# A change to a kernel

A Trainium2 kernel in raw Bass. Each change is traced through the code before it is run; then its result is given, and at the end why.

## The inputs

From the reference program:

~~~python
D_MODEL = 1024
BATCH = 1
SEQ = 512
DEPTH = 2
GRID_W = 64
CTX_LEN = 256
HA = 4
DA = 64
HB = 8
NOPE_B = 64
ROPE_B = 32
V_B = 64
Q_RANK = 256
KV_RANK = 128
HC = 8
KVC = 2
G_C = HC // KVC
DC = 64
WINDOW = 128
BRANCH_W = 512
N_BRANCH = 3
Q_BLOCK = 128
D_FF = 2816
CONV_W = 3
ROPE_BASE = 10000.0
EPS = 1e-6
NEG_INF = -1e30
N_MOD = 6
MLA_SCALE = (NOPE_B + ROPE_B) ** -0.5
IN_WIDTHS = (HA * 2 * DA, HA * 2 * DA, HA * 2 * DA, Q_RANK, KV_RANK, ROPE_B, HC * DC, KVC * DC, KVC * DC)
IN_SPLITS = tuple(int(v) for v in np.cumsum(IN_WIDTHS)[:-1])
N_IN = int(sum(IN_WIDTHS))
MIX_WIDTH = D_MODEL
SSD_HEADS = 8
SSD_HEAD_DIM = 64
SSD_INNER = SSD_HEADS * SSD_HEAD_DIM
SSD_GROUPS = 2
SSD_STATE = 128
SSD_CONV = 4
SSD_CHUNK = 256
SSD_XBC = SSD_INNER + 2 * SSD_GROUPS * SSD_STATE
SC_HEADS = 4
SC_HEAD_DIM = 64
SC_WIDTH = SC_HEADS * SC_HEAD_DIM
SC_CONV = 3
NSA_HEADS = 4
NSA_HEAD_DIM = 64
NSA_WIDTH = NSA_HEADS * NSA_HEAD_DIM
NSA_KV = NSA_HEAD_DIM
CMP_BLOCK = 32
NEG = -1e30
def setup_inputs(seed=0):
    out = dict(first_inputs(seed))
    for name, value in second_inputs(seed + 1).items():
        if name != "x":
            out[name + "_2"] = value
    return out
def setup_inputs(seed=0):
    import zlib
    import numpy as np
    out = dict(_drawn_inputs(seed))
    spreads = {}
    factors = {'g_norm1': 8.0,
     'lam': 5.02,
     'g_diff': 8.0,
     'g_cq': 8.0,
     'g_ckv': 8.0,
     'sink': 8.0,
     'b_gate': 8.0,
     'g_norm2': 3.742,
     'conv_b': 3.916,
     'ssd_d_2': 5.028,
     'ssd_norm_w_2': 3.178,
     'cmp_k_pos_2': 64.0,
     'cmp_v_pos_2': 29.553,
     'ffn_norm_w_2': 3.112,
     'ffn_conv_b_2': 3.179,
     'final_norm_w_2': 8.738,
     'cmp_k_w1_2': 3.162,
     'cmp_k_w2_2': 3.18}
    for name, (base, spread) in spreads.items():
        noise = np.random.default_rng([zlib.crc32(name.encode()), seed]).standard_normal(out[name].shape)
        drawn = base * np.exp(spread * noise) if base else spread * noise
        out[name] = jnp.asarray(drawn.astype(out[name].dtype))
    for name, factor in factors.items():
        out[name] = (out[name] * factor).astype(out[name].dtype)
    return out
~~~

## The kernel

This version passes the check below. Parts that the changes do not touch are left out, as marked.

~~~python
from contextlib import ExitStack, nullcontext
import numpy as np
import concourse.bass as bass
from concourse import mybir
F32 = mybir.dt.float32
F32R = mybir.dt.float32r
ALU = mybir.AluOpType
ACT = mybir.ActivationFunctionType
AX = mybir.AxisListType
P = 128
D = 1024
KT = D // P
LAT, CTX = 512, 256
T = CTX + LAT
LATC, CTXC = (CTX, T), (0, CTX)
# ... lines 16 to 24 left out
BANK = 512
class Signal:
    def __init__(self, sem):
        self.sem, self.base = sem, 0
# ... lines 29 to 49 left out
class Core:
    def __init__(self, nc, ctx, inp, out, sources, small_at, tables_at):
# ... lines 52 to 58 left out
        self.probs = with_ctx.sbuf("probs", P, 4, T)
# ... lines 60 to 68 left out
        self.psum = ctx.enter_context(nc.psum_tensor("banks", [P, 8, BANK], F32))
        self.signals = {}
        def signal(name):
            self.signals[name] = Signal(ctx.enter_context(nc.semaphore(name)))
            return self.signals[name]
# ... lines 74 to 87 left out
        self.inverse_ready = signal("inverse_ready")
# ... lines 89 to 94 left out
        self.scores_ready = signal("scores_ready")
        self.max_ready = signal("max_ready")
        self.exp_ready = signal("exp_ready")
        self.probs_ready = signal("probs_ready")
        self.probs_turned = signal("probs_turned")
        self.turned_copied = signal("turned_copied")
        self.output_ready = signal("output_ready")
        self.output_stored = signal("output_stored")
# ... lines 103 to 107 left out
        self.column_ready = signal("column_ready")
# ... lines 109 to 137 left out
        self.square_weights = signal("square_weights")
        self.weighted_ready = signal("weighted_ready")
        self.weighted_added = signal("weighted_added")
# ... lines 141 to 146 stand in the diff
        if name in ("ones", "ident"):
            return self.basics[:, int(name == "ident"), :]
        at, width = self.tables_at[name]
        return self.tables[:, at:at + width]
    def vec(self, name):
        at, width = self.small_at[name]
# ... lines 153 to 166 left out
    def ends(self, **raised):
        for name, n in raised.items():
            self.signals[name].stage_ends(n)
# ... lines 170 to 174 left out
        def _(sp):
            for target, name in ((k.small[:, :], "small"), (k.cond, "cond"), (lams, "lam"),
                                 (k.basics[:, :, :], "basics")):
                sp.dma_start(target, k.inp[name]).then_inc(k.prep_loaded.sem, 16)
            sp.wait_ge(*k.prep_loaded(4 * 16))
            sp.dma_start(k.stream[:, :, :], k.inp["tokens"]).then_inc(k.tokens_loaded.sem, 16)
            for n in range(ADA_PRODUCTS):
                sp.dma_start(k.product_panels[:, n * D:(n + 1) * D], k.ada_sources[n]).then_inc(k.product_panels_landed.sem, 16)
        @block.gpsimd
        def _(pool):
            for n in range(ADA_RING):
                pool.dma_start(k.ada_ring[:, n, :], k.ada_sources[ADA_PRODUCTS + n]).then_inc(k.ada_landed[n], 16)
# ... lines 187 to 216 left out
        def _(act):
            act.wait_ge(*k.prep_loaded(4 * 16))
            act.activation(k.vec("cond"), k.vec("cond"), ACT.Silu)
            act.activation(k.cond, k.cond, ACT.Silu)
            act.wait_ge(*k.prep_vector(5))
            act.activation(k.scalars[:, 4:8], k.scalars[:, 0:4], ACT.Exp).then_inc(k.prep_scalar.sem, 1)
    k.ends(prep_loaded=64, prep_vector=12, prep_scalar=1, taps_added=16, hidden_ready=16,
           product_stored=16, gate_product=16)
def modulation_tile(k, dve, n, ring_at, done, slots):
    l, tile = divmod(n, 48)
    dve.wait_ge(k.ada_landed[ring_at % ADA_RING], 16 * (ring_at // ADA_RING + 1))
    for s in range(modulated_streams(n)):
        if done >= slots:
            dve.wait_ge(*k.modulated(done - slots + 1))
        at = D * (done % slots)
# ... lines 232 to 245 left out
        at = n - ADA_PRODUCTS
# ... lines 247 to 251 left out
    at = 8 + 24 * which
# ... lines 253 to 255 left out
def norm(k, groups, dim, ranges, split=None, modulation=None, summed=False, ahead=0, block=None, epsilon=12):
# ... lines 257 to 260 left out
    before = [sum(len(ranges_of[h]) for h in range(g)) for g in range(len(groups) + 1)]
# ... lines 262 to 264 left out
    def sums(g, s):
# ... lines 266 to 270 left out
        def _(pool):
            subtract_ahead(k, pool, min(ahead, 1))
# ... lines 273 to 308 left out
        def _(pe):
            n = 0
            for g, group in enumerate(() if summed else groups):
                if g >= 2:
                    pe.wait_ge(*k.deviation_ready(before[g - 1]))
                for i in range(len(group)):
                    pe.wait_ge(*k.squares_ready(n + 1))
                    for s, (a, b, _) in enumerate(ranges_of[g]):
                        last = pe.matmul(k.psum[:, sums(g, s), 0:b - a], k.table("ones"),
                                         k.probs[:, n % 2, a:b], start=(i == 0), stop=(i == len(group) - 1))
                    last.then_inc(k.squares_summed.sem, 1)
                    n += 1
# ... lines 321 to 355 left out
    k.ends(squares_ready=squares, squares_summed=squares, deviation_ready=before[-1],
           inverse_ready=before[-1], scaled_ready=tiles_before[-1],
           high_ready=len(flat) if split else 0, low_ready=len(flat) if split and not going_on else 0,
           normed_ready=len(flat) if going_on else 0,
           gains_ready=1 if modulation else 0)
# ... lines 361 to 368 left out
def split_tiles(k, block, sources, highs, lows, panel_split=False):
    @block.scalar
    def _(act):
        if not panel_split:
            split_ahead(k, act, 1)
        for source, high in zip(sources, highs):
            act.activation(high, source, ACT.Copy).then_inc(k.high_ready.sem, 1)
    @block.vector
    def _(dve):
        if not panel_split:
            split_low(k, dve, k.next_panel, 0, KT * P, k.high_ready(1))
        for n, (source, high, low) in enumerate(zip(sources, highs, lows)):
            dve.wait_ge(*k.high_ready(n + 2))
            dve.tensor_tensor(low, source, high.bitcast(F32), ALU.subtract).then_inc(k.normed_ready.sem, 1)
    k.ends(high_ready=len(sources), normed_ready=len(sources))
# ... lines 384 to 404 left out
def split_parts(k, n0, r, at, width=P):
# ... lines 406 to 408 left out
LATENT_KV, ROPE_KEY, WINDOW_VALUES = 2, 3, 17
ROTATED = range(ROPE_KEY, WINDOW_VALUES)
def project_inputs(k, l, context, mixed, highs, lows, keys, values, latents, window_keys, window_values):
# ... lines 412 to 414 left out
    columns = [LATC, CTXC]
# ... lines 416 to 428 left out
    def table(q):
        return "32" if q == ROPE_KEY else "64"
# ... lines 431 to 537 left out
        def _(pool):
            if ada:
                load_modulations(k, pool, ADA_PRODUCTS, ada - ADA_PRODUCTS, ADA_RING)
            split_low(k, pool, n0, 0, KT * P, k.high_ready(1))
            for q in ROTATED:
                i = q - ROPE_KEY
                pool.wait_ge(*stored(q))
                if i == 0:
                    pool.wait_ge(*k.constants_loaded(16))
                else:
                    pool.wait_ge(*k.roped(i))
                pool.tensor_tensor(k.probs[:, 0, 0:LAT], targets[q][:, CTX:T], k.table(f"cos_{table(q)}"),
                                   ALU.mult).then_inc(k.cosine_part.sem, 1)
# ... lines 551 to 706 left out
    k.ends(constants_loaded=16, squares_ready=squared + 3, squares_summed=squared + 2, deviation_ready=2 + latent_sums,
           inverse_ready=2 + latent_sums, scaled_ready=2 * KT + 2 * len(queried) + 2, rounded_ready=2 * KT,
# ... lines 709 to 713 left out
        k.ends(modulated=k.rows_done, tokens_loaded=16, product_panels_landed=16 * ADA_PRODUCTS, modulation_products=1,
               modulation_rows=2, rows_copied=2)
def project_latents(k, l, context, mixed, keys, values, latents, rope_queries, rope_moved, squares):
    nc = k.nc
    n0 = k.take_panels(2)
    columns = [LATC, CTXC]
    queried = columns if context else columns[:1]
    inverse = k.head_inverse
    scratch = k.turned
# ... lines 723 to 731 left out
    with nc.Block() as block:
        @block.sync
        def _(sp):
# ... lines 735 to 738 left out
            for m in range(2):
                sp.wait_ge(*k.roped(m + 1))
                for at in range(0, P, 32):
                    sp.dma_start(rope_moved[at:at + 32, m, :], rope_queries[at ^ 32:(at ^ 32) + 32, m, CTX:T]).then_inc(
# ... lines 743 to 801 left out
        def _(pool):
            for m in range(2):
                pool.wait_ge(*k.product_stored(m + 1))
                pool.tensor_tensor(scratch[:, 2 * m, 0:LAT], rope_queries[:, m, CTX:T], k.table("cos_32"),
                                   ALU.mult).then_inc(k.cosine_part.sem, 1)
        @block.scalar
        def _(act):
            act.activation(inverse[:, :], squares[:, :], ACT.Sqrt, bias=k.scalars[:, 12:13],
                           scale=1.0 / P).then_inc(k.deviation_ready.sem, 1)
            for q, (_, _, job_columns, target) in enumerate(jobs):
                act.wait_ge(*k.product_ready(q + 1))
                for s, (a, b) in enumerate(job_columns):
                    last = act.activation(target[:, a:b], bank(q, s), ACT.Copy, scale=96 ** -0.5 if q < 6 else 1.0)
                last.then_inc(k.product_stored.sem, 1)
            for t in range(TOKENS):
                q = TILES + t
                act.wait_ge(*k.product_ready(q + 1))
                act.activation(values[:, t, :], k.psum[:, 2 * (q % 2), :], ACT.Copy).then_inc(k.product_stored.sem, 1)
        @block.vector
        def _(dve):
            def spread(h):
                at = 6 * h
                view = k.probs[:, h, :].rearrange("p (a b) -> p a b", b=P)
                ident = k.table("ident").unsqueeze(1).to_broadcast([P, 6, P])
                dve.tensor_tensor(view, ident, inverse[:, at:at + 6].unsqueeze(2).to_broadcast([P, 6, P]),
                                  ALU.mult).then_inc(k.diagonal_ready.sem, 1)
# ... lines 828 to 835 left out
            def store_head(h):
                dve.wait_ge(*k.head_turned(h + 1))
                for s, (a, b) in enumerate(queried):
                    dve.tensor_scalar(mixed[:, h, a:b], k.psum[:, 6 + s, 0:b - a], gain, None, ALU.mult).then_inc(
                        k.head_stored.sem, 1)
            dve.wait_ge(*k.deviation_ready(1))
            dve.reciprocal(inverse[:, :], inverse[:, :]).then_inc(k.inverse_ready.sem, 1)
            dve.wait_ge(*k.inverse_ready(1))
            for h in range(4):
                spread(h)
            rotate(0)
            store_head(0)
            rotate(1)
            for h in range(1, 4):
                store_head(h)
# ... lines 851 to 857 stand in the diff
    per = 1 if combined else 2
    slots = len(turned)
# ... lines 860 to 865 stand in the diff
    def probs(m):
        return tiles[m % 6][:, 0:steps[m // 2]["keys"]]
    def scores(m, keys):
# ... lines 869 to 879 stand in the diff
                for j in range(2):
                    if t >= 1:
                        pe.wait_ge(*k.max_ready(2 * t + j - 1))
                parts = len(steps[t]["maps"][0])
                for i in range(parts):
                    for j in range(2):
                        a, b, stationary, moving, begins, ends = steps[t]["maps"][j][i]
                        last = pe.matmul(scores(j, T)[:, a:b], stationary, moving, start=begins, stop=ends)
                        if i == parts - 1:
# ... lines 889 to 900 stand in the diff
                pe.wait_ge(*k.turned_copied(per * (t + 1)))
                if step["first"] and groups[t] >= 2:
                    pe.wait_ge(*k.output_stored(groups[t] - 1))
                parts = chunks(step)
                for c, size in parts:
                    for j in range(per):
                        weights = turned[(per * t + j) % slots][0:size, c * P:(c + 1) * P]
                        operands = (weights, step["values"][0][c]) if combined else (step["values"][j][c], weights)
                        out = result(t) if combined else result(t)[64 * j:64 * j + 64, :]
                        last = pe.matmul(out, *operands, start=(step["first"] and c == 0),
                                         stop=(step["last"] and c == len(parts) - 1))
                last.then_inc(k.output_ready.sem, 1)
# ... lines 913 to 922 left out
        def _(dve):
# ... lines 924 to 929 left out
            def maximum(t, j):
                m, step = 2 * t + j, steps[t]
                bias, sink = one(biases, m), step["sink"]
# ... lines 933 to 938 stand in the diff
            def normalise(t, j):
                m, step = 2 * t + j, steps[t]
                p, total, inverse = probs(m), one(sums, m), one(inverses, m)
                dve.wait_ge(*k.exp_ready(m + 1))
                if step["sink"] is not None:
                    link(dve.tensor_tensor(total, total, one(sinks, m), ALU.add))
                if step["keep"] is not None:
                    link(dve.scalar_tensor_tensor(p, p, 1.0, step["keep"], ALU.mult, ALU.mult, accum_out=total))
                    link(dve.tensor_scalar(total, total, 1e-20, None, ALU.max))
                if combined and t >= 3:
                    dve.wait_ge(*k.output_stored(t - 2))
                link(dve.reciprocal(inverse, total))
                if combined and j == 1:
# ... lines 952 to 954 left out
                    dve.scalar_tensor_tensor(first, p, inverse, first, ALU.mult, ALU.add).then_inc(
                        k.probs_ready.sem, 1)
                elif combined:
                    pass
                elif step["gate"] is not None:
                    dve.tensor_scalar(p, p, inverse, step["gate"][j], ALU.mult, ALU.mult).then_inc(
# ... lines 961 to 976 stand in the diff
                sources, highs, lows, gain, inverse = beside
                if 0 <= t - 2 < 4:
                    dve.scalar_tensor_tensor(sources[t - 2], sources[t - 2], gain[:, t - 2:t - 1], inverse, ALU.mult,
# ... lines 980 to 986 left out
            for t in range(U + behind + 1):
                if behind == 1:
                    normalise_both(t - 1)
                if t < U:
                    maximum(t, 0)
                    maximum(t, 1)
                if behind == 2:
# ... lines 994 to 999 stand in the diff
        @block.scalar
        def _(act):
            def exponential(t, j):
# ... lines 1003 to 1009 stand in the diff
            def copy(t, j):
                n, rows, width = per * t + j, min(P, steps[t]["keys"]), len(chunks(steps[t])) * P
                act.wait_ge(*k.probs_turned(n + 1))
                if n >= slots:
                    act.wait_ge(*k.output_ready((n - slots) // per + 1))
                act.activation(turned[n % slots][0:rows, 0:width], turning()[0:rows, 0:width],
                               ACT.Copy).then_inc(k.turned_copied.sem, 1)
            def square(t):
                act.wait_ge(*k.output_stored(t + 1))
                if t >= 12:
                    act.wait_ge(*k.squares_ready(t - 11))
                act.activation(scratch[:, t % 12, :], steps[t]["out"], ACT.Square,
                               accum_out=steps[t]["square"]).then_inc(k.squares_ready.sem, 1)
            def round_beside(t):
# ... lines 1024 to 1026 left out
                if 0 <= t - 5 < len(sources):
                    if t - 5 < 4:
                        act.wait_ge(*k.scaled_ready(t - 4))
                    act.activation(highs[t - 5], sources[t - 5], ACT.Copy).then_inc(k.rounded_ready.sem, 1)
            for t in range(U + behind):
                if t >= behind:
                    copy(t - behind, 0)
                if t < U:
# ... lines 1035 to 1041 stand in the diff
                if beside is not None:
                    round_beside(t)
                if scratch is not None and t >= 4:
# ... lines 1045 to 1051 stand in the diff
           normed_ready=0 if beside is None else len(beside[0]))
def merge(k, block, l, mixed, highs, lows, merged, context, ada):
    nc, count = k.nc, 24
    @block.scalar
    def _(act):
        split_ahead(k, act, 1)
        if ada:
            act.wait_ge(*k.prep_loaded(16))
            act.activation(k.cond, k.cond, ACT.Silu).then_inc(k.prep_scalar.sem, 1)
    @block.gpsimd
    def _(pool):
        if ada:
            load_modulations(k, pool, ADA_FIRST, ada)
# ... lines 1065 to 1068 left out
    width, gate_width = 12 * P, KT * P
    bias = k.vec(f"b_gate{l}")
    regions = [(0, LATC)] + ([(1, CTXC)] if context else [])
    before = (-2, 0, 1, 3, 5, 6)
# ... lines 1073 to 1078 left out
    def _(sp):
        if ada:
            sp.dma_start(k.cond, k.inp["cond"]).then_inc(k.prep_loaded.sem, 16)
        with sp.Fori(0, count // 2 - 1) as i:
            for r in range(2):
                sp.wait_ge(*k.product_ready(i * (2 * R) + (r + 1) * R))
                sp.dma_start(k.ring[:, (n0 + r) % RING, 0:width], array[i * 2 + r + 2]).then_inc(
                    k.panel_landed[(n0 + r) % RING], 16)
        for j in (count - 2, count - 1):
            sp.wait_ge(*k.product_ready(R * (j + 1)))
            k.load_panel(sp, n0 + j + RING)
    @block.tensor
    def _(pe):
        with pe.Fori(0, count // 6) as i:
            for q in range(6):
# ... lines 1094 to 1096 left out
                for region, (a, b) in regions:
                    gate, part = banks(q, region)
# ... lines 1099 to 1107 left out
    def _(act):
        for n in range(count):
            i, q = divmod(n, 6)
            if n + 1 < count:
                split_high(k, act, n0, n + 1, gate_width, k.product_ready(R * n) if n else None)
            for region, (a, b) in regions:
                act.wait_ge(*k.product_ready(n * R + region + 1))
                act.wait_ge(*k.gate_product(i * (10 * R) + before[q] * R))
                act.activation(k.probs[:, q % 2, a:b], banks(q, region)[0], ACT.Sigmoid,
                               bias=bias[:, q % 3 * KT + n // 3:q % 3 * KT + n // 3 + 1]).then_inc(
                                   k.gates_ready.sem, 1)
    @block.vector
    def _(dve):
# ... lines 1121 to 1127 left out
        def body(i, final):
            step = 0
            for q in range(6):
# ... lines 1131 to 1135 left out
                for region, (a, b) in regions:
# ... lines 1137 to 1143 left out
                    dve.wait_ge(*k.gate_product(i * (10 * R) + step))
# ... lines 1145 to 1147 left out
                    dve.wait_ge(*k.gate_product(i * (10 * R) + step))
# ... lines 1149 to 1166 left out
    k.ends(product_ready=R * count, gates_ready=R * count, gate_product=R * 40, high_ready=count,
           low_ready=count, modulated=k.modulated_count, prep_loaded=16 if ada else 0,
           prep_scalar=1 if ada else 0)
def merge_in_parts(k, block, l, mixed, part_highs, part_lows, highs, lows, merged):
# ... lines 1171 to 1173 left out
    width = 12 * P
# ... lines 1175 to 1179 left out
    def _(sp):
        with sp.Fori(0, count // 2 - 1) as i:
            for r in range(2):
                sp.wait_ge(*k.low_ready(i * 2 + (r + 1)))
                sp.dma_start(k.ring[:, (n0 + r) % RING, 0:width], array[i * 2 + r + 2]).then_inc(
                    k.panel_landed[(n0 + r) % RING], 16)
        for j in (count - 2, count - 1):
            sp.wait_ge(*k.low_ready(j + 1))
            k.load_panel(sp, n0 + j + RING)
    @block.tensor
    def _(pe):
        for branch in range(3):
            with pe.Fori(0, KT // 2) as i:
                for r in range(2):
                    n = branch * KT + r
                    gate, part = banks(r)
# ... lines 1196 to 1247 left out
    k.ends(product_ready=count, gates_ready=count, gate_product=2 * count, high_ready=count,
           low_ready=count, rounded_ready=12, normed_ready=12)
def add_product(k, highs, lows, kt, halves, regions, scale, squares, block, gains=None, weighted=None):
    nc, tiles = k.nc, KT
# ... lines 1252 to 1256 left out
    per, body_tiles = kt // halves, 2
# ... lines 1258 to 1263 left out
    width = per * P
# ... lines 1265 to 1269 left out
    def _(sp):
        with sp.Fori(0, total - 1) as i:
            for r in range(RING):
                sp.wait_ge(*k.low_ready(i * RING + (r + 1)))
                sp.dma_start(k.ring[:, (n0 + r) % RING, 0:width], array[i * RING + (r + RING)]).then_inc(
                    k.panel_landed[(n0 + r) % RING], 16)
        for j in range(count - RING, count):
            sp.wait_ge(*k.low_ready(j + 1))
            k.load_panel(sp, n0 + j + RING)
# ... lines 1279 to 1397 left out
    k.ends(product_ready=count, product_stored=R * tiles, high_ready=count, low_ready=count,
           squares_ready=tiles if squares else 0, squares_added=tiles - 2 if squares else 0,
           square_weights=0 if gains is None else 4, weighted_ready=0 if gains is None else tiles,
           weighted_added=0 if gains is None else tiles - 2)
def split_unscaled(k, block, gain, highs, lows, inverse, epsilon=12, inverted=True):
    first, width = k.next_panel, KT * P
    x = k.stream[:, :, CTX:T]
    @block.scalar
    def _(act):
        split_high(k, act, first, 0, width, None)
        for c in range(KT):
            act.activation(highs[:, c, :], x[:, c, :], ACT.Copy, scale=gain[:, c:c + 1]).then_inc(
                k.rounded_ready.sem, 1)
            if c == 3:
                split_high(k, act, first, 1, width, None)
        act.activation(inverse, k.psum[:, SQUARES_BANK, 0:LAT], ACT.Sqrt, bias=k.scalars[:, epsilon:epsilon + 1],
                       scale=1.0 / D).then_inc(k.deviation_ready.sem, 1)
    @block.vector
    def _(dve):
        split_low(k, dve, first, 0, width, k.high_ready(1))
        for c in range(KT):
            dve.wait_ge(*k.rounded_ready(c + 1))
            dve.scalar_tensor_tensor(lows[:, c, :], x[:, c, :], gain[:, c:c + 1], highs[:, c, :].bitcast(F32),
                                     ALU.mult, ALU.subtract).then_inc(k.normed_ready.sem, 1)
            if c == 4:
                split_low(k, dve, first, 1, width, k.high_ready(2))
        if inverted:
            dve.wait_ge(*k.deviation_ready(1))
            dve.reciprocal(inverse, inverse).then_inc(k.inverse_ready.sem, 1)
            dve.wait_ge(*k.inverse_ready(1))
    k.ahead = 2
    k.ends(rounded_ready=KT, normed_ready=KT, deviation_ready=1, inverse_ready=1 if inverted else 0)
def ffn_up(k, block, highs, lows, hidden_highs, hidden_lows, n, weights, biases, causal, late=None):
# ... lines 1431 to 1435 left out
    width = KT * P
# ... lines 1437 to 1447 left out
    def _(sp):
        with sp.Fori(0, count // 2 - 1) as i:
            for r in range(2):
                sp.wait_ge(*k.low_ready(i * 2 + (r + 1)))
                sp.dma_start(k.ring[:, (n0 + r) % RING, 0:width], array[i * 2 + (r + 2)]).then_inc(
                    k.panel_landed[(n0 + r) % RING], 16)
        for j in range(2 * (count // 2 - 1), count):
            sp.wait_ge(*k.low_ready(j + 1))
            k.load_panel(sp, n0 + j + RING)
# ... lines 1457 to 1596 left out
    k.ends(product_ready=count, high_ready=count, low_ready=count, centre_ready=count,
           taps_added=2 * count, gated_ready=FF_TILES + shared, hidden_ready=FF_TILES + shared,
           shifted_ready=FF_TILES, roped=FF_TILES, scaled_ready=count if shared else 0)
def feed_forward(k, columns, stream, normalise, conv, scale, causal, squares, gain=None, following=None):
# ... lines 1601 to 1626 left out
    def _(pool):
        subtract_ahead(k, pool, 1)
    @block.scalar
    def _(act):
        for s, (a, b) in enumerate((LATC, CTXC)):
            act.activation(k.probs[:, 2, a:b], k.psum[:, SQUARES_BANK + s, 0:b - a], ACT.Sqrt,
                           bias=k.scalars[:, 12:13], scale=1.0 / D).then_inc(k.deviation_ready.sem, 1)
        split_ahead(k, act, ahead)
        for q, (c, s, a, b) in enumerate(units):
            act.wait_ge(*k.scaled_ready(q + 1))
            act.activation(highs[:, c, a:b], target[:, c, a:b], ACT.Identity, bias=shift(c, s)).then_inc(
                k.high_ready.sem, 1)
# ... lines 1639 to 1662 left out
    k.ends(deviation_ready=2, inverse_ready=2, scaled_ready=len(units), high_ready=len(units),
           normed_ready=len(units), gains_ready=1)
# ... lines 1665 to 1667 left out
def both_streams(k, l, block, highs, lows, hidden_highs, hidden_lows, weights, biases, scale):
# ... lines 1669 to 1687 left out
        phase, at = divmod(f, HALF_TILES)
# ... lines 1689 to 1693 left out
        phase, at = divmod(f, HALF_TILES)
# ... lines 1695 to 1698 left out
    def _(sp):
        for j in range(total):
            sp.wait_ge(*k.low_ready(j + 1))
            k.load_panel(sp, n0 + j + RING)
# ... lines 1703 to 1778 left out
    def _(pool):
        for m in range(1, KT - 1):
            pool.wait_ge(*k.squares_ready(m + 1))
            if m >= 2:
                pool.wait_ge(*k.squares_added(m - 1))
            pool.tensor_tensor(k.probs[:, 2, :], k.probs[:, 2, :], k.probs[:, m % 2, :], ALU.add).then_inc(
                k.squares_added.sem, 1)
    @block.scalar
    def _(act):
# ... lines 1788 to 1795 left out
        def high_hidden(f):
            act.wait_ge(*k.hidden_ready(f + 1))
            act.activation(hidden_highs[:, f % HALF_TILES, :], buffer(f, 0), ACT.Copy).then_inc(
# ... lines 1799 to 1813 left out
        def square(t):
# ... lines 1815 to 1874 left out
    k.ends(product_ready=2 * phase_products, high_ready=total, low_ready=total, centre_ready=4 * FF_TILES,
           taps_added=8 * FF_TILES, gated_ready=FF_TILES, hidden_ready=FF_TILES, shifted_ready=FF_TILES,
           roped=FF_TILES, product_stored=4 * KT, squares_ready=KT, squares_added=KT - 2)
# ... lines 1878 to 1884 left out
            with ExitStack() as inner:
                norm_streams(k, l, block, Scope(k, inner).sbuf("normed", P, KT, T), highs, lows, units)
            hidden = [scope.sbuf(f"hidden_{part}", P, HALF_TILES, T, dtype=F32R) for part in ("high", "low")]
            both_streams(k, l, block, highs, lows, *hidden, *conv, k.mods[:, l, 40:48, :])
# ... lines 1889 to 1896 stand in the diff
            for at in range(a, b, BANK)]
def first_model_layer(k, l):
    context = l < DEPTH - 1
    ada = 2 * 48 - ADA_FIRST if l == 0 else 0
    with ExitStack() as outer:
        scope = Scope(k, outer)
        mixed = scope.sbuf("mixed", P, 12, T)
# ... lines 1904 to 1929 left out
    for stream, columns in enumerate(() if context else (LATC,)):
# ... lines 1931 to 1936 left out
def mix_branches(k, l, scope, mixed, highs, lows, context):
    window_keys = scope.sbuf("window_keys", P, T)
    window_values = scope.sbuf("window_values", P, 6, P)
    keys = scope.sbuf("keys", P, 4, T)
    values = scope.sbuf("values", P, 6, 512)
    latents = scope.sbuf("latents", P, 4, T)
# ... lines 1943 to 1947 left out
        k.scratch = keys.rearrange("p a b -> p (a b)")
# ... lines 1949 to 1955 left out
    k.turned = scope.sbuf("probs_turned", P, 4, T)
    turned = [k.turned[:, s, :] for s in range(4)]
    q_tiles = [(CTX + P * i, T) for i in range(4)] + ([(P * i, CTX) for i in range(2)] if context else [])
    halves = [slice(64 * j, 64 * j + 64) for j in range(2)]
    steps = []
    for h in range(4):
        for at, end in q_tiles:
            maps = [segments(mixed[rows, h, at:at + P], keys[rows, h, :], 0, end) for rows in halves]
            steps.append(step(maps, end, [[values[:, c, P * h:P * h + P] for c in range(end // P)]],
                              mixed[:, h, at:at + P], mask=k.scalars[:, 14:15].to_broadcast([P, end]),
                              subtract=k.scalars[:, 8 + l:9 + l],
                              square=squares[:, 6 * h + at // P:6 * h + at // P + 1]))
    attention(k, steps, turned[0:2], turned[2:4], scratch=rope_queries.rearrange("p a b -> p (a b)").rearrange("p (a b) -> p a b", b=P))
    project_latents(k, l, context, mixed, keys, values, latents, rope_queries, rope_moved, squares)
    steps = []
    for pair in range(4):
        for at, end in q_tiles:
            maps = []
            for j, rows in enumerate(halves):
                turn, beside = (slice(64 * j + 32 * x, 64 * j + 32 * x + 32) for x in (pair % 2, 1 - pair % 2))
                rotary = segments(rope_queries[turn, pair // 2, at:at + P], latents[turn, 3, :], 0, min(end, BANK),
                                  begins=False)
                if end > BANK:
                    rotary.append((BANK, end, rope_moved[beside, pair // 2, at - CTX:at - CTX + P],
                                   latents[beside, 3, BANK:end], False, True))
                maps.append(segments(mixed[rows, 4 + pair, at:at + P], keys[rows, pair, :], 0, end, ends=False) + rotary)
            steps.append(step(maps, end, [[values[:, c, 128 * pair + 64 * j:128 * pair + 64 * j + 64]
                                           for c in range(end // P)] for j in range(2)],
                              mixed[:, 4 + pair, at:at + P], mask=k.scalars[:, 14:15].to_broadcast([P, end])))
# ... lines 1985 to 1990 stand in the diff
            tokens = ([1 + n] if n > 0 else []) + [0, 1, 2 + n] + ([3 + n] if n < 3 else [])
            width = P * len(tokens)
            mask = wide[:, 0 if n > 0 else P:5 * P if n < 3 else 4 * P]
            maps = []
            for rows in halves:
                query = mixed[rows, 8 + r, at:at + P]
                near = [(P * (1 + n), P)] if n > 0 else []
                near += [(0, CTX), (at, min(2, 4 - n) * P)]
                parts, place = [], 0
                for source, size in near:
                    for part in ((BANK - place, size - BANK + place) if place < BANK < place + size else (size,)):
                        parts.append((place, place + part, query, window_keys[rows, source:source + part], True, True))
# ... lines 2003 to 2015 stand in the diff
WITH_HEADS = 5 + CONVOLVED
LAST_JOB = WITH_HEADS + 11
def second_branches(k, l, tile, highs, lows, gain, epsilon, inverse):
    nc = k.nc
    mixed = tile[:, 0:8, :]
# ... lines 2021 to 2024 left out
    columns, gates = tile[:, 34, 0:64], tile[:, 34, 64:112]
    hid, hid_rows = tile[:, 34, 112:176], tile[0:64, 34, 176:304]
    cmp_keys, cmp_values = tile[:, 34, 304:335], tile[0:31, 34, 336:400]
    both, q, ks, kw = tile[:, 35, :], tile[:, 36:38, :], tile[:, 38, :], tile[:, 39, :]
    values = tile[:, 33, :].rearrange("p (a b) -> p a b", b=P)
# ... lines 2030 to 2045 left out
    def turned(r):
# ... lines 2047 to 2051 left out
    with nc.Block() as block:
        split_unscaled(k, block, gain, highs, lows, inverse, epsilon, inverted=False)
# ... lines 2054 to 2056 left out
        def _(sp):
            for panel in range(LAST_JOB + 1):
                sp.wait_ge(*k.low_ready(panel + 1))
                k.load_panel(sp, n0 + panel + RING)
                if panel == WITH_HEADS + HEADS:
                    sp.wait_ge(*k.output_ready(4 * HEADS))
                    for part in range(4):
                        sp.dma_start(cmp_weights[:, part, :], k.inp[f"cmp2_{l}"][part]).then_inc(
                            k.blocks_landed.sem, 16)
        @block.tensor
        def _(pe):
# ... lines 2068 to 2097 left out
            def products_of_group(g):
                pe.wait_ge(*k.gated_ready(CONVOLVED))
                for j in range(4):
                    n = 4 * g + j
                    pe.wait_ge(*(k.turned_copied(n - 3) if g else k.column_ready(j + 1)))
                    pe.matmul(k.psum[:, 3 + j, j * P:LAT], b_tiles[:, g, j * P:(j + 1) * P],
                              c_tiles[:, g, j * P:LAT], start=True, stop=True).then_inc(k.matrix_ready.sem, 1)
            def spread_total(h):
                if h >= 2:
                    pe.wait_ge(*k.decay_argument(4 * (h - 1)))
                else:
                    pe.wait_ge(*k.turned_copied(8))
                pe.matmul(select_bank(h), k.table("select")[0:8, h * P:(h + 1) * P], total, start=True,
                          stop=True).then_inc(k.scores_ready.sem, 1)
            def weigh_head(h):
                rows = slice(64 * (h % 2), 64 * (h % 2) + 64)
                if h >= 4 and h % 2 == 0:
                    pe.wait_ge(*k.output_stored(h - 3))
                for j in range(4):
                    n = 4 * h + j
                    pe.wait_ge(*k.weights_ready(n + 1))
                    pe.matmul(pair_bank(h // 2)[rows, j * P:LAT], xdt[:, j, 64 * h:64 * h + 64],
                              k.probs[:, n % 4, j * P:LAT], start=(j == 0), stop=(j == 3)).then_inc(
                                  k.output_ready.sem, 1)
            def swap(r):
                pe.wait_ge(*turned(r))
                if r >= 1:
                    pe.wait_ge(*k.sine_part(r))
                pe.matmul(k.psum[:, 7, 0:LAT], k.table("swap_64"), turns[r][0], start=True, stop=True).then_inc(
# ... lines 2127 to 2136 left out
            def turn_blocks():
                pe.wait_ge(*k.block_gated(1))
                pe.transpose(k.psum[:, 4, 0:64], hid_rows, k.table("ident")[0:64, 0:64]).then_inc(
# ... lines 2140 to 2289 left out
                pool.tensor_tensor(view, view, k.table("keep"), ALU.mult).then_inc(k.pool_link.sem, 1)
# ... lines 2291 to 2463 left out
    k.ends(product_ready=jobs, product_scaled=jobs, product_stored=jobs - CONVOLVED, high_ready=jobs, low_ready=jobs,
           centre_ready=CONVOLVED, taps_added=3 * CONVOLVED, gated_ready=CONVOLVED, steps_value=3, steps_argument=3,
           steps_turned=2, steps_stored=2, swapped_ready=4, column_ready=4, matrix_ready=8, turned_copied=8,
           pool_link=8, scores_ready=HEADS, decay_argument=N, decay_ready=N, weights_ready=N, output_ready=N,
           output_stored=8, rope_swapped=5, cosine_part=5, sine_part=5, roped=5, blocks_landed=64, blocks_gathered=5,
           block_product=3, block_gated=2, squares_ready=4, squares_summed=1, deviation_ready=1, inverse_ready=2,
# ... lines 2470 to 2497 left out
        def _(sp):
            sp.dma_start(target, k.inp[name]).then_inc(k.constants_loaded.sem, 16)
# ... lines 2500 to 2523 left out
        def _(sp):
            for c in range(KT):
                sp.wait_ge(*k.scaled_ready(c + 1 - KT))
                sp.dma_start(out[:, c, :], k.stream[:, c, CTX:T]).then_inc(k.result_stored.sem, 16)
            sp.wait_ge(*k.result_stored(16 * KT))
# ... lines 2529 to 2710 left out
~~~

## The check

Each version is built for the chip and then run in the instruction-level simulator with its race detector on. The run must end, and the outputs must be finite and agree with the reference within bounds. A version can fail by a data race, a semaphore race, a deadlock, NaN or inf, wrong values, a read of memory that it has not written, or a refusal by the build. The simulator fills memory that was never written with NaN and refuses most reads of bytes that still belong to an earlier tile.

## Change 1, to the kernel above

~~~diff
--- before.py
+++ after.py
@@ -141,6 +141,7 @@
         self.root_ready = signal("root_ready")
         self.gain_applied = signal("gain_applied")
         self.stream_scaled = signal("stream_scaled")
+        self.inverse_widened = signal("inverse_widened")
         self.ada_landed = [ctx.enter_context(nc.semaphore(f"modulation_panel_landed_{s}")) for s in range(ADA_RING)]
         self.panel_landed = [ctx.enter_context(nc.semaphore(f"panel_landed_{s}")) for s in range(RING)]
     def table(self, name):
@@ -851,7 +852,7 @@
     k.ends(deviation_ready=1, inverse_ready=1, product_ready=TILES + TOKENS, product_stored=TILES + TOKENS,
            diagonal_ready=4, head_turned=4, head_stored=4 * len(queried), roped=2, halves_moved=128, rope_swapped=2, cosine_part=2, sine_part=2,
            constants_loaded=16)
-def attention(k, steps, turned, spare, scratch=None, one_behind=False, beside=None):
+def attention(k, steps, turned, spare, scratch=None, one_behind=False, beside=None, scaled_late=False):
     nc = k.nc
     U = len(steps)
     combined = steps[0]["subtract"] is not None
@@ -860,6 +861,10 @@
     groups = [sum(step["last"] for step in steps[:t]) for t in range(U)]
     behind = 1 if one_behind else 2
     sums, biases, sinks, inverses = (k.scalars[:, 32 + 6 * i:38 + 6 * i] for i in range(4))
+    spare_pair = None
+    if scaled_late:
+        spare_pair = spare
+        spare = [spare_pair[:, s, :] for s in range(2)]
     tiles = [k.probs[:, s, :] for s in range(4)] + spare
     def one(columns, m):
         return columns[:, m % 6:m % 6 + 1]
@@ -869,11 +874,30 @@
         return k.psum[:, 2 * (m % 2):2 * (m % 2) + 2, :].rearrange("p a b -> p (a b)")[:, 0:keys]
     def turning():
         return k.psum[:, 4:6, :].rearrange("p a b -> p (a b)")
+    def pair_columns(columns, t):
+        return columns[:, 2 * t % 6:2 * t % 6 + 2]
+    def sink_places(t):
+        keys = steps[t]["keys"]
+        pair = k.probs[:, 2 * t % 6:2 * t % 6 + 2, :] if 2 * t % 6 < 4 else spare_pair
+        return pair[:, :, keys:keys + 1].rearrange("p a b -> p (a b)")
+    def widened(t):
+        return turned[2 * t % slots][:, T - P:T]
+    def spread(t):
+        return turned[(2 * t + 1) % slots][:, steps[t]["keys"]:steps[t]["keys"] + P]
     def chunks(step):
         return [(c, min(P, step["keys"] - c * P)) for c in range((step["keys"] + P - 1) // P)]
     def result(t):
         return k.psum[:, 6 + groups[t] % 2, 0:P]
     with nc.Block() as block:
+        @block.gpsimd
+        def _(pool):
+            for t in range(U if scaled_late else 0):
+                pool.wait_ge(*k.inverse_ready(t + 1))
+                if t >= 2:
+                    pool.wait_ge(*k.probs_turned(2 * (t - 1)))
+                pool.tensor_copy(widened(t).rearrange("p (a b) -> p a b", a=2),
+                                 pair_columns(inverses, t).unsqueeze(2).to_broadcast([P, 2, P // 2])).then_inc(
+                                     k.inverse_widened.sem, 1)
         @block.tensor
         def _(pe):
             def score(t):
@@ -889,12 +913,15 @@
                             last.then_inc(k.scores_ready.sem, 1)
             def turn(t, j):
                 n = per * t + j
-                pe.wait_ge(*k.probs_ready(n + 1))
+                pe.wait_ge(*(k.exp_ready(n + 1) if scaled_late else k.probs_ready(n + 1)))
                 if n >= 1:
                     pe.wait_ge(*k.turned_copied(n))
                 for c, size in chunks(steps[t]):
                     last = pe.transpose(turning()[0:size, c * P:(c + 1) * P],
                                         probs(2 * t + j)[:, c * P:c * P + size], k.table("ident"))
+                if scaled_late and j == 1:
+                    pe.wait_ge(*k.inverse_widened(t + 1))
+                    last = pe.transpose(turning()[:, steps[t]["keys"]:steps[t]["keys"] + P], widened(t), k.table("ident"))
                 last.then_inc(k.probs_turned.sem, 1)
             def weigh(t):
                 step = steps[t]
@@ -933,6 +960,10 @@
                 dve.wait_ge(*k.scores_ready(m + 1))
                 if t >= 3:
                     dve.wait_ge(*k.probs_turned(per * (t - 3) + min(j, per - 1) + 1))
+                if scaled_late and j == 0:
+                    if t >= 3:
+                        dve.wait_ge(*k.probs_turned(per * (t - 3) + 2))
+                    dve.tensor_copy(sink_places(t), step["negated"]).then_inc(k.column_ready.sem, 1)
                 dve.tensor_tensor_reduce(probs(m), scores(m, step["keys"]), step["mask"], -1.0,
                                          3e38 if sink is None else sink[j][1], ALU.add, ALU.min,
                                          accum_out=bias).then_inc(k.max_ready.sem, 1)
@@ -961,16 +992,32 @@
                         k.probs_ready.sem, 1)
                 else:
                     dve.tensor_scalar(p, p, inverse, None, ALU.mult).then_inc(k.probs_ready.sem, 1)
+            def invert_both(t):
+                dve.wait_ge(*k.exp_ready(2 * t + 2))
+                if t >= 3:
+                    dve.wait_ge(*k.inverse_widened(t - 2))
+                dve.reciprocal(pair_columns(inverses, t), pair_columns(sums, t)).then_inc(k.inverse_ready.sem, 1)
+            def copy_second(t):
+                n, width = 2 * t + 1, steps[t]["keys"] + P
+                dve.wait_ge(*k.probs_turned(n + 1))
+                if n >= slots:
+                    dve.wait_ge(*k.output_ready((n - slots) // per + 1))
+                    dve.wait_ge(*k.output_stored((n - slots) // per + 1))
+                dve.tensor_copy(turned[n % slots][:, 0:width], turning()[:, 0:width]).then_inc(k.turned_copied.sem, 1)
             def store(t):
                 if steps[t]["last"]:
                     dve.wait_ge(*k.output_ready(t + 1))
-                    if combined:
+                    if scaled_late:
+                        copied = dve.tensor_tensor(steps[t]["out"], result(t), spread(t), ALU.mult)
+                    elif combined:
                         copied = dve.tensor_scalar(steps[t]["out"], result(t), one(inverses, 2 * t), None, ALU.mult)
                     else:
                         copied = dve.tensor_copy(steps[t]["out"], result(t))
                     copied.then_inc(k.output_stored.sem, 1)
             def normalise_both(t):
-                if 0 <= t < U:
+                if 0 <= t < U and scaled_late:
+                    invert_both(t)
+                elif 0 <= t < U:
                     normalise(t, 0)
                     normalise(t, 1)
             def split_beside(t):
@@ -994,6 +1041,8 @@
                     normalise_both(t - 1)
                 if t > behind:
                     store(t - behind - 1)
+                if scaled_late and behind <= t < U + behind:
+                    copy_second(t - behind)
                 if beside is not None:
                     split_beside(t)
             k.linked = linked
@@ -1003,7 +1052,12 @@
                 m, step = 2 * t + j, steps[t]
                 p, bias = probs(m), one(biases, m)
                 act.wait_ge(*k.max_ready(m + 1))
-                if step["sink"] is not None:
+                if scaled_late:
+                    act.wait_ge(*k.column_ready(t + 1))
+                    if t >= 3:
+                        act.wait_ge(*k.inverse_ready(t - 2))
+                    p = tiles[m % 6][:, 0:step["keys"] + 1]
+                elif step["sink"] is not None:
                     act.activation(one(sinks, m), step["sink"][j][0], ACT.Exp, bias=bias)
                 act.activation(p, p, ACT.Exp, bias=bias, scale=-1.0, accum_out=one(sums, m)).then_inc(
                     k.exp_ready.sem, 1)
@@ -1035,7 +1089,7 @@
                     exponential(t, 0)
                     if behind == 1:
                         exponential(t, 1)
-                if t >= behind and per == 2:
+                if t >= behind and per == 2 and not scaled_late:
                     copy(t - behind, 1)
                 if t < U and behind == 2:
                     exponential(t, 1)
@@ -1045,7 +1099,8 @@
                     square(t - 4)
             for t in range(U - 2, U) if scratch is not None else ():
                 square(t)
-    k.ends(scores_ready=2 * U, max_ready=2 * U, exp_ready=2 * U, probs_ready=per * U, probs_turned=per * U,
+    k.ends(scores_ready=2 * U, max_ready=2 * U, exp_ready=2 * U, probs_ready=0 if scaled_late else per * U,
+           probs_turned=per * U, inverse_ready=U if scaled_late else 0, column_ready=U if scaled_late else 0, inverse_widened=U if scaled_late else 0,
            turned_copied=per * U, output_ready=U, output_stored=sum(step["last"] for step in steps),
            vector_link=k.linked, squares_ready=0 if scratch is None else U,
            scaled_ready=0 if beside is None else 4, rounded_ready=0 if beside is None else len(beside[0]),
@@ -1889,8 +1944,8 @@
 def take_split_ring(k, scope, width=SPLIT_SLOT):
     k.splits = [scope.sbuf(f"split_{part}", P, RING, width, dtype=F32R) for part in ("high", "low")]
 def step(maps, keys, values, out, mask=None, keep=None, sink=None, gate=None, subtract=None, first=True,
-         last=True, square=None):
-    return dict(maps=maps, keys=keys, values=values, out=out, mask=mask, keep=keep, sink=sink, gate=gate,
+         last=True, square=None, negated=None):
+    return dict(negated=negated, maps=maps, keys=keys, values=values, out=out, mask=mask, keep=keep, sink=sink, gate=gate,
                 subtract=subtract, first=first, last=last, square=square)
 def segments(query, keys, a, b, begins=True, ends=True):
     return [(at - a, min(at + BANK, b) - a, query, keys[:, at:min(at + BANK, b)], begins, ends)
@@ -1985,6 +2040,7 @@
     attention(k, steps, turned, [latents[:, 0, :], latents[:, 1, :]], one_behind=True)
     steps, wide = [], k.tables[:, 0:5 * P]
     for r in range(4):
+        negated = k.scalars[:, 16 + 8 * l + r:21 + 8 * l + r:4]
         sink = [(k.vec(f"sink{l}")[:, h:h + 1], k.scalars[:, 16 + 8 * l + h:17 + 8 * l + h]) for h in (r, 4 + r)]
         for n in range(4):
             at = CTX + P * n
@@ -2003,13 +2059,14 @@
                         place, source = place + part, source + part
                 maps.append(parts)
             steps.append(step(maps, width, [[window_values[:, t, rows] for t in tokens] for rows in halves],
-                              mixed[:, 8 + r, at:at + P], mask=mask, sink=sink))
+                              mixed[:, 8 + r, at:at + P], mask=mask, sink=sink, negated=negated))
         for n in range(2 if context else 0):
             at = P * n
             maps = [segments(mixed[rows, 8 + r, at:at + P], window_keys[rows, :], 0, CTX) for rows in halves]
             steps.append(step(maps, CTX, [[window_values[:, t, rows] for t in range(2)] for rows in halves],
-                              mixed[:, 8 + r, at:at + P], mask=k.scalars[:, 14:15].to_broadcast([P, CTX]), sink=sink))
-    attention(k, steps, turned, [latents[:, 0, :], latents[:, 1, :]])
+                              mixed[:, 8 + r, at:at + P], mask=k.scalars[:, 14:15].to_broadcast([P, CTX]), sink=sink,
+                              negated=negated))
+    attention(k, steps, turned, latents[:, 0:2, :], scaled_late=True)
 CONVOLVED = 8
 GATED = range(1 + CONVOLVED, 5 + CONVOLVED)
 HEADS = 8
~~~

### Trace

1. Hunks in order.
 - A signal `inverse_widened` is added.
 - `attention` gains `scaled_late`; `spare` becomes a [P,2,T] pair, and the list is rebuilt from it.
 - Helpers: `pair_columns`, `sink_places` (column `keys` of two probability tiles), `widened` (columns 640:768 of `turned[2t%4]`), `spread` (columns keys:keys+128 of `turned[(2t+1)%4]`).
 - A Pool loop broadcasts the inverses.
 - `turn` waits for `exp_ready` and adds a transpose into `turning()` (banks 4, 5).
 - `maximum` copies the negated sinks.
 - `invert_both`, `copy_second` and a multiplying `store` are added on VectorE.
 - `exponential` covers keys+1 columns; the second ScalarE copy is dropped.
 - `k.ends` totals change; `step` gains `negated`; the window steps use all of this.

2. Shapes. Window steps have 4 or 5 tokens, so `keys` is 512 or 640; context steps have 256. The sink column is at 512, 640 or 256, below T=768. `widened` is 640:768. `spread` ends at 640, 768 or 384. In `turning()` (1024 columns) the extra transpose lands at 512:640 or 640:768 in bank 5, or 256:384 in bank 4. No single transpose crosses a bank, as the Trainium skill's PSUM page requires of a matmul output.

3. Is the algebra right? `maximum` stores -(score+mask) and takes the minimum together with `sink[j][1]`, which is scalars column 16+8l+h, the negated sink. `exp(-p+bias)` on the sink column then gives exp(sink-max), and `accum_out` includes it, as the removed `total + sinks` did. `negated` is `16+8l+r : 21+8l+r : 4`, columns 16+8l+r and 20+8l+r, which match h=r and 4+r; for l=1, r=3 these are 27 and 31. `widened` holds inverse j in columns 64j..64j+63; transposed, row d carries the inverse of head d//64 for each query. `result(t)` has head j on rows 64j. The product is the same quotient, applied late. The bias includes the sink, so every exponential is at most about 1 and the sum is positive.

4. Probability slots. The pair starts at 2t%6 = 0, 2, 4; 4 selects `spare_pair`, whose rows are the same `latents` slices as `tiles[4:6]`. At t=3 the sink copy touches both tiles of step 0. Could tile 1 still be in use? `dve.wait_ge(*k.probs_turned(per * (t - 3) + 2))` asks for 2, the second turn of step 0. A sink column at 512 inside an older 640-wide tile is covered too. The reduce that follows writes 0:keys, disjoint from the column. ScalarE waits for `max_ready(m + 1)` and `column_ready(t + 1)` before reading both.

5. Sums and inverses. At t=3 the exponential rewrites sums 0:2; `inverse_ready(t - 2)` is 1, the reciprocal of step 0. `invert_both(3)` rewrites inverses 0:2 after `inverse_widened(1)`, the Pool read of step 0. It reads sums after `exp_ready(2t+2)`. Biases: the second maximum at t=3 waits for a turn of step 0, and that turn waited on the exponential that read the bias. No `vector_link` chain is needed, since the reciprocal has no VectorE producer.

6. Pool. At t=2 it rewrites `turned[0][:, 640:768]` after `probs_turned(2)`, the last transpose of step 0; at t=10 it waits for 18, the second turn of step 8. ScalarE's `copy(t, 0)` writes that slot only up to column 640, and `weigh` reads only chunks below 640, so neither touches the region. Operands are SBUF on both sides, [P,2,64] each. GpSimd touches no PSUM. The PE read waits for `inverse_widened(t+1)`, and the increment of `probs_turned` sits on this last transpose; matmuls complete in program order according to the Trainium skill's TensorE page, so it covers the chunks before it.

7. Two engines now raise `turned_copied`: can a wait be met by the wrong one? `copy(t,0)` raises it to 2t+1. `turn(t,1)` waits for exactly 2t+1, and `copy_second(t)` waits for that turn through `probs_turned(2t+2)`. `turn(t+1,0)` waits for 2t+2, and the next ScalarE copy waits for that turn. The increments alternate in a forced chain. The same chain keeps VectorE and ScalarE reads of banks 4 and 5 apart from each other and from PE writes.

8. `copy_second` rewrites `turned[1]` at t=2 (n=5): `output_ready(1)` covers the PE reads of step 0, and `output_stored(1)` the VectorE read of `spread(0)`. At t=10, n=21: (21-4)//2+1 = 9, the end of step 8, the slot's previous user. `store(t)` reads `spread(t)` after `output_ready(t+1)`; that weigh waited for the VectorE copy's own `turned_copied`, so the same-engine read is ordered by completion. `store` has one PSUM input and one SBUF input, which is legal. All 128 rows read by `copy_second` are written, since every chunk is 128 wide.

9. Deadlock? VectorE iteration t runs maximum(t), invert(t-1), store(t-3), copy_second(t-2). ScalarE runs copy(t-2,0) and then both exponentials.
 - copy_second(0), at t=2, needs turn(0,1): ScalarE's copy(0,0), issued before exponential(2), and the widened inverse from invert(0) at t=1. Both come earlier.
 - store(0) at t=3 needs weigh(0), which needs copy_second(0) from t=2. maximum(3) needs turn(0,1), already finished.
 - Middle, t=10: copy_second(8) needs store(6), issued at t=9. exponential(10) needs invert(7), at t=8.
 - Last, U=24: invert(23) at t=24, copy_second(23) at t=25, store(23) at t=26, inside `range(U + behind + 1)`.
 The PE order of score, turn and weigh is left out. The old turn(t) also depended on VectorE work placed after maximum(t+1), so moving to `inverse_widened` asks nothing later of that order; the new link from copy_second(t-2) to weigh(t-3) is harmless if weigh(t-3) precedes turn(t-1,0).

10. Totals. 2U exponentials, 2U turns, 2U copies (U on each engine), U reciprocals, U sink copies and U Pool copies match `k.ends`; `probs_ready` is never raised and is ended with 0. In the unscaled calls the Pool body is empty and the old branches remain.

11. Build rules. `sink_places` merges a two-tile dimension with a size-1 dimension; the result is a two-element pattern with step T=768, legal in hardware. Whether the builder merges over the unit dimension is not shown. The [P,2] strided read of `negated` is an ordinary pattern. Any existing `block.gpsimd` body in omitted lines is also unseen.

12. Weighing. No printed line leaves a race, an unwritten read or a changed value. The riskiest new access is `copy_second` overwriting `spread` of two steps before, closed by `dve.wait_ge(*k.output_stored((n - slots) // per + 1))`. What remains is the unseen PE loop order and the unit-dimension rearrange. A pass is expected.

Verdict before the run: it passes the check (chance of passing: 80 in 100).

### Result

The version passed the check. It also gave the right result on a Trainium2 chip.

## Why change 1 passed

A near version failed with a data race:

~~~text
PsumBankConflict: PSUM bank conflict (core 0): Activation READ(banks) and the earlier PE WRITE(banks) both use PSUM bank 5, partitions 0-31, and nothing orders them: the earlier instruction is PE instruction #2075 and engine Activation is only synchronized with PE instructions through #2074.
Prior Instruction I-4820 :  PE Matmult wait:S[inverse_widened]>=1 out=[dt.float32@banks_set+2816:[[4096, 128], [1, 128]]] in=[dt.float32@ones_and_identity_1_set+128:[[256, 128], [1, 128]], dt.float32@probs_turned_3_set+640:[[3072, 128], [1, 128]]] start_tensor_calc=True stop_tensor_calc=True is_transpose=True tile_size=(128, 128) tile_position=(0, 0)  update:S[inverse_turned]++1
[cut]
~~~

From that version to this one (the hunks that bear on the fault; 4 others are left out):

~~~diff
--- before.py
+++ after.py
@@ -884,9 +882,7 @@
         return pair[:, :, keys:keys + 1].rearrange("p a b -> p (a b)")
     def widened(t):
-        return turned[t % 2][:, T - P:T]
-    def spread_stored(t):
-        return turned[2 + t % 2][:, T - P:T]
+        return turned[2 * t % slots][:, T - P:T]
     def spread(t):
-        return k.psum[:, 5, 2 * P + P * (t % 2):3 * P + P * (t % 2)]
+        return turned[(2 * t + 1) % slots][:, steps[t]["keys"]:steps[t]["keys"] + P]
     def chunks(step):
         return [(c, min(P, step["keys"] - c * P)) for c in range((step["keys"] + P - 1) // P)]
@@ -924,4 +920,7 @@
                     last = pe.transpose(turning()[0:size, c * P:(c + 1) * P],
                                         probs(2 * t + j)[:, c * P:c * P + size], k.table("ident"))
+                if scaled_late and j == 1:
+                    pe.wait_ge(*k.inverse_widened(t + 1))
+                    last = pe.transpose(turning()[:, steps[t]["keys"]:steps[t]["keys"] + P], widened(t), k.table("ident"))
                 last.then_inc(k.probs_turned.sem, 1)
             def weigh(t):
@@ -930,9 +929,4 @@
                 if step["first"] and groups[t] >= 2:
                     pe.wait_ge(*k.output_stored(groups[t] - 1))
-                if scaled_late:
-                    pe.wait_ge(*k.inverse_widened(t + 1))
-                    if t >= 2:
-                        pe.wait_ge(*k.inverse_stored(t - 1))
-                    pe.transpose(spread(t), widened(t), k.table("ident")).then_inc(k.inverse_turned.sem, 1)
                 parts = chunks(step)
                 for c, size in parts:
@@ -1005,16 +999,15 @@
                 dve.reciprocal(pair_columns(inverses, t), pair_columns(sums, t)).then_inc(k.inverse_ready.sem, 1)
             def copy_second(t):
-                n, rows, width = 2 * t + 1, min(P, steps[t]["keys"]), len(chunks(steps[t])) * P
+                n, width = 2 * t + 1, steps[t]["keys"] + P
                 dve.wait_ge(*k.probs_turned(n + 1))
                 if n >= slots:
                     dve.wait_ge(*k.output_ready((n - slots) // per + 1))
-                dve.tensor_copy(turned[n % slots][0:rows, 0:width], turning()[0:rows, 0:width]).then_inc(
-                    k.turned_copied.sem, 1)
+                    dve.wait_ge(*k.output_stored((n - slots) // per + 1))
+                dve.tensor_copy(turned[n % slots][:, 0:width], turning()[:, 0:width]).then_inc(k.turned_copied.sem, 1)
             def store(t):
                 if steps[t]["last"]:
                     dve.wait_ge(*k.output_ready(t + 1))
                     if scaled_late:
-                        dve.wait_ge(*k.inverse_stored(t + 1))
-                        copied = dve.tensor_tensor(steps[t]["out"], result(t), spread_stored(t), ALU.mult)
+                        copied = dve.tensor_tensor(steps[t]["out"], result(t), spread(t), ALU.mult)
                     elif combined:
                         copied = dve.tensor_scalar(steps[t]["out"], result(t), one(inverses, 2 * t), None, ALU.mult)
@@ -1069,9 +1062,4 @@
                 act.activation(p, p, ACT.Exp, bias=bias, scale=-1.0, accum_out=one(sums, m)).then_inc(
                     k.exp_ready.sem, 1)
-            def store_inverse(t):
-                act.wait_ge(*k.inverse_turned(t + 1))
-                if t >= 2:
-                    act.wait_ge(*k.output_stored(t - 1))
-                act.activation(spread_stored(t), spread(t), ACT.Copy).then_inc(k.inverse_stored.sem, 1)
             def copy(t, j):
                 n, rows, width = per * t + j, min(P, steps[t]["keys"]), len(chunks(steps[t])) * P
~~~

The place most easily broken is PSUM bank 5, which holds columns 512:1024 of `turning()`. In the near version `weigh` transposed the inverses into `k.psum[:, 5, 2 * P + P * (t % 2):...]` and raised only `inverse_turned`. The message's write at +2816 is 5*512+256, so it is `spread(0)`. The Activation read is not named. It is likely `copy(1, 0)`: step 1 has 640 keys, so its read reaches columns 0:128 of bank 5, and it waits for `probs_turned`, consistent with synchronization through #2074. `store_inverse(0)` waited for `inverse_turned`, so it fits less well. The columns were disjoint; the message and the Trainium skill's PSUM page both judge by bank and quadrant.

Here the transpose is the last one of `turn(t, 1)`, ahead of `last.then_inc(k.probs_turned.sem, 1)`. That turn waits for `turned_copied(2t+1)`, so ScalarE's copy has finished; `copy_second` waits for `probs_turned(2t+2)`; the next turn waits for `turned_copied(2t+2)`. One chain hands banks 4 and 5 round. `store` reads the spread from an SBUF copy, as it did in the near version; that copy is now made by `copy_second`, which guards it with `output_stored`. The version passed and was right on the chip; no chip run of the near version is shown.

The trace in hindsight. The forecast was right. Step 7 decided it: `turned_copied` and `probs_turned` alternate in a chain that separates every access to banks 4 and 5. Recounting found `copy_second` at n=5 and n=21 asking for 1 and 9, the Pool waits at 2 and 18, and the last store at t=26, all as stated. Step 12 named the SBUF overwrite in `copy_second` as the riskiest access, a real hazard that its line closes, while the near version broke on bank 5. Step 9 rested on the left-out PE loop order and step 11 on the builder accepting the unit-dimension `rearrange`; the pass settles both for this build.

To carry over. When a new transpose result is placed in spare columns of a PSUM bank that another engine reads, check that the semaphore that engine waits for also covers the new write, because disjoint columns of one bank and quadrant still conflict.
